# A change to a kernel

A Trainium2 kernel in Tile. Each change is traced through the code before it is run; then its result is given, and at the end why.

## The inputs

From the reference program:

~~~python
D_MODEL = 1024
BATCH = 1
SEQ = 512
DEPTH = 1
GRID_W = 64
CTX_LEN = 256
N_HEADS = 8
N_KV_HEADS = 2
HEAD_DIM = 64
GQA_GROUP = N_HEADS // N_KV_HEADS
ATT_WIDTH = N_HEADS * HEAD_DIM
KV_WIDTH = N_KV_HEADS * HEAD_DIM
CONV_WIDTH = D_MODEL - ATT_WIDTH
CONV_GROUPS = 8
CONV_K = 3
WINDOW = 128
BLOCK = 128
ROPE_THETA = 10000.0
N_EXPERTS = 16
EC_CAPACITY_FACTOR = 2
D_EXPERT = 1024
EPS = 1e-6
IN_WIDTH = ATT_WIDTH + 2 * KV_WIDTH + 3 * CONV_WIDTH
SPLIT_POINTS = [ATT_WIDTH, ATT_WIDTH + KV_WIDTH, ATT_WIDTH + 2 * KV_WIDTH,
                ATT_WIDTH + 2 * KV_WIDTH + CONV_WIDTH, ATT_WIDTH + 2 * KV_WIDTH + 2 * CONV_WIDTH]
DEPTH_2 = 2
N_MIXERS = 2
N_POOL_LAYERS = (DEPTH_2 + 1) // 2
N_MLA_LAYERS = DEPTH_2 // 2
POOL_WINDOWS = (2, 4, 8, 16)
N_POOL_GROUPS = len(POOL_WINDOWS)
POOL_GROUP = D_MODEL // N_POOL_GROUPS
N_HEADS_2 = D_MODEL // 128
QK_NOPE = 128
QK_ROPE = 64
QK_HEAD = QK_NOPE + QK_ROPE
V_HEAD = 128
Q_LORA = 3 * D_MODEL // 4
Q_BLOCK = 128
def setup_inputs(seed=0):
    out = dict(first_inputs(seed))
    for name, value in second_inputs(seed + 1).items():
        if name != "x":
            out[name + "_2"] = value
    return out
def setup_inputs(seed=0):
    import zlib
    import numpy as np
    out = dict(_drawn_inputs(seed))
    spreads = {}
    factors = {'ctx': 3.254,
     'b_ada': 4.1,
     'sink': 8.0,
     'g_ffn': 2.806,
     'mla_q_norm_2': 8.0,
     'mla_kv_norm_2': 7.184,
     'mla_q_head_norm_2': 8.0,
     'mla_k_head_norm_2': 8.0}
    for name, (base, spread) in spreads.items():
        noise = np.random.default_rng([zlib.crc32(name.encode()), seed]).standard_normal(out[name].shape)
        drawn = base * np.exp(spread * noise) if base else spread * noise
        out[name] = __import__('jax').numpy.asarray(drawn.astype(out[name].dtype))
    for name, factor in factors.items():
        out[name] = (out[name] * factor).astype(out[name].dtype)
    return out
~~~

## The kernel

This version passes the check below. Parts that the changes do not touch are left out, as marked.

~~~python
from contextlib import ExitStack
import numpy as np
import concourse.bass as bass
import concourse.tile as tile
from concourse import mybir
from concourse._compat import with_exitstack
F32 = mybir.dt.float32
F32R = mybir.dt.float32r
BF = mybir.dt.bfloat16
I32 = mybir.dt.int32
AF = mybir.ActivationFunctionType
OP = mybir.AluOpType
AX = mybir.AxisListType
PSUM = bass.MemoryType.PSUM
P = 128
D = 1024
S = 512
T = S // P
K = D // P
L = 256
TC = L // P
H = 8
KV = 2
HD = 64
NE = 16
CAP = 64
DE = 1024
EPS = 1e-6
DFF = 2816
FB = DFF // P
H2 = 8
NOPE = 128
ROPE = 64
QK = NOPE + ROPE
QL = 768
KL = 256
NEG = -1.0e30
TWO_PI = 6.283185307179586
# ... lines 39 to 41 left out
PI_LO = 3.1415925
MAGIC = 12582912.0
NR = 4
NU = 4
C_COS, C_SIN, C_INV, C_RCNT, C_CMOD, C_IOTA, C_ID = 0, 128, 384, 416, 432, 433, 497
C_KEEP = C_PREV = 625
C_NEXT, C_SUT, C_SEL, C_END = 753, 881, 1009, 1265
# ... lines 49 to 72 left out
def bands():
    b = np.zeros((P, 4, BANDW), np.float32)
    i, j = np.arange(P)[:, None], np.arange(256)[None, :]
    for g in range(4):
        w = 2 << g
        inside = (j >= i) & (j - i < w)
        b[:, g, P:P + 256] = inside / np.float32(w) - (i == j)
        b[:, g, P + 256:] = inside / np.minimum(j + 1, w).astype(np.float32) - (i == j)
    return b.reshape(P, 4 * BANDW)
def f(ap):
    return ap.bitcast(F32)
class Weights:
    def __init__(self, nc, raw, sp):
        self.nc, self.raw, self.sp = nc, raw, sp
        self.chunks, self.units = [], []
        self.tiles, self.left, self.ready = {}, [], {}
        self.dma_at, self.split_at, self.use_at, self.low = 0, 0, 0, 0
        self.pending_raw = None
        self.look = NU - 2
        self.n = 0
        self.pool_every = 0
    def chunk(self, srcs, shape):
        self.chunks.append((srcs, shape))
        self.left.append(0)
        return len(self.chunks) - 1
    def unit(self, c, pick, raw=False):
        self.units.append((c, pick, raw))
        self.left[c] += 1
    def _dma(self, upto):
        while self.dma_at <= min(upto, len(self.chunks) - 1):
            srcs, shape = self.chunks[self.dma_at]
            n = int(np.prod(shape[1:]))
            t = self.raw.tile([P, 2048], F32, name="wraw", tag="wraw")
            v = t[:, :n]
            if len(shape) == 3:
                v = v.rearrange("p (a b) -> p a b", b=shape[2])
            for p0, p1, ap in srcs:
                self.nc.sync.dma_start(out=v[p0:p1], in_=ap)
            self.tiles[self.dma_at] = v
            self.dma_at += 1
    def _used(self, c):
        self.left[c] -= 1
        while self.low < len(self.left) and self.left[self.low] == 0 and self.low < self.dma_at:
            self.low += 1
        self._dma(self.low + NR - 1)
    def start(self):
        self._dma(NR - 1)
    def _split(self, i):
        c, pick, raw = self.units[i]
        self._dma(c)
        src = pick(self.tiles[c])
# ... lines 124 to 127 left out
        hi = self.sp.tile([P, 1024], F32R, name="whi", tag="whi")[:, :a * b].rearrange("p (a b) -> p a b", b=b)
        lo = self.sp.tile([P, 1024], F32R, name="wlo", tag="wlo")[:, :a * b].rearrange("p (a b) -> p a b", b=b)
        self.nc.scalar.copy(out=hi, in_=src)
# ... lines 131 to 134 left out
    def ahead(self):
        while self.split_at < len(self.units) and self.split_at < self.use_at + self.look:
            if self.units[self.split_at][2] and self.split_at > self.use_at:
                break
            self._split(self.split_at)
            self.split_at += 1
    def next(self):
        if self.pending_raw is not None:
            self._used(self.pending_raw)
            self.pending_raw = None
        i = self.use_at
        if self.split_at <= i:
            self._split(i)
            self.split_at = i + 1
        self.use_at += 1
        self.ahead()
        c, _, raw = self.units[i]
        if raw:
            self.pending_raw = c
        return self.ready.pop(i)
@with_exitstack
def tile_net(ctx, tc, I, out, taps=None):
    nc = tc.nc
    V, A, PE, G = nc.vector, nc.scalar, nc.tensor, nc.gpsimd
    def tap(name, ap):
        if taps is not None and name in taps:
            nc.gpsimd.dma_start(out=taps[name], in_=ap)
    const = ctx.enter_context(tc.tile_pool(name="const", bufs=1))
    raw = ctx.enter_context(tc.tile_pool(name="raw", bufs=NR))
    wsp = ctx.enter_context(tc.tile_pool(name="wsp", bufs=NU))
    big = ctx.enter_context(tc.tile_pool(name="big", bufs=2))
    small = ctx.enter_context(tc.tile_pool(name="small", bufs=8))
    psh = [None, None]
    def open_ps():
        psh[1] = ExitStack()
        psh[0] = psh[1].enter_context(tc.tile_pool(name="ps", bufs=2, space=PSUM))
# ... lines 171 to 174 left out
    W = Weights(nc, raw, wsp)
    def psA():
        return psh[0].tile([P, 1024], F32, name="pA", tag="pA")
    def psB():
        return psh[0].tile([P, 512], F32, name="pB", tag="pB")
    def psC():
        return psh[0].tile([P, 512], F32, name="pC", tag="pC")
    turn = [0]
    def psBC():
        turn[0] ^= 1
        return psB() if turn[0] else psC()
    cst = const.tile([P, C_KEEP], F32, name="cst")
    X = const.tile([P, T, D], F32, name="X")
    Xf = X.rearrange("p t d -> p (t d)")
    nc.scalar.dma_start(out=cst, in_=I["cst"][:, 0:C_KEEP])
    cst2 = Xf[:, 3 * D:3 * D + C_END - C_KEEP]
    nc.scalar.dma_start(out=cst2, in_=I["cst"][:, C_KEEP:C_END])
    ident = cst[:, C_ID:C_ID + P]
    identb = const.tile([P, P], BF, name="identb")
    prevb = const.tile([P, P], BF, name="prevb")
    nextb = const.tile([P, P], BF, name="nextb")
    V.tensor_copy(identb, ident)
    sutb = const.tile([P, P], BF, name="sutb")
    for b_, c0 in ((prevb, C_PREV), (nextb, C_NEXT), (sutb, C_SUT)):
        V.tensor_copy(b_, cst2[:, c0 - C_KEEP:c0 - C_KEEP + P])
    mhalf = const.tile([P, 8], F32, name="mhalf")
    V.memset(mhalf, -0.5)
    def mm3(o, a, b, first, last):
        PE.matmul(o, a[0], b[0], start=first, stop=False)
        PE.matmul(o, a[0], b[1], start=False, stop=False)
        PE.matmul(o, a[1], b[0], start=False, stop=last)
    def split(hi, lo, src, eng=None):
        if eng is V:
            V.tensor_copy(hi, src)
        else:
            A.copy(out=hi, in_=src)
        V.tensor_sub(lo, src, f(hi))
    def rstd_of(ss, n):
        w = ss.shape[1]
        ms = small.tile([P, 8], F32, name="ms", tag="ms")[:, :w]
        r = small.tile([P, 8], F32, name="rstd", tag="rstd")[:, :w]
        G.tensor_scalar(ms, ss, 1.0 / n, EPS, op0=OP.mult, op1=OP.add)
        G.tensor_tensor(out=r, in0=ms, in1=mhalf[:, :w], op=OP.pow)
        return r
    def bcast(pool, row, n, name, tag=None):
        t = pool.tile([P, n], F32, name=name, tag=tag or name)
        nc.gpsimd.dma_start(out=t, in_=row.to_broadcast([P, n]))
        return t
    def row_rstd(pool, src, n, parts=None):
        junk = pool.tile([P, D], BF, name="junk", tag="junk", bufs=1)
        ss = small.tile([P, 8], F32, name="ss", tag="ss")
        A.activation(junk[:, :n], src, AF.Square, accum_out=ss[:, 0:1])
        return rstd_of(ss[:, 0:1], n)
    def norm_rows(pool, src, gain, shift=None, inplace=False):
        n = src.shape[-1]
        r = row_rstd(pool, src, n)
        h = src if inplace else pool.tile([P, D], F32, name="hrow", tag="hrow", bufs=2)[:, :n]
        V.scalar_tensor_tensor(h, src, r, gain, op0=OP.mult, op1=OP.mult)
        if shift is not None:
            V.tensor_add(h, h, shift)
        return h
    def transposed(src, n, put):
        for g in range(0, n, 4):
            m = min(4, n - g)
            p = psBC()
            pv = p[:, :m * P].rearrange("p (a b) -> p a b", b=P)
            for a in range(m):
                PE.transpose(pv[:, a, :], src[:, (g + a) * P:(g + a + 1) * P], ident)
            put(g, m, pv)
    def split_into(dst, t):
        def put(g, m, pv):
            split(dst[0][:, g:g + m, t * P:(t + 1) * P], dst[1][:, g:g + m, t * P:(t + 1) * P], pv)
        return put
    def pair(name="xT", k=K, n=S):
        a = big.tile([P, K * S], F32R, name=name + "h", tag="bigh", bufs=1)[:, :k * n]
        b = big.tile([P, K * S], F32R, name=name + "l", tag="bigl", bufs=1)[:, :k * n]
        return [v.rearrange("p (k n) -> p k n", n=n) for v in (a, b)]
    w_ada, w_in, w_out = I["w_ada"][0], I["w_in"][0], I["w_out"][0]
    def rows(ap, r0, nk, c0, nc_):
        return ap[r0:r0 + nk * P, c0:c0 + nc_].rearrange("(k p) n -> p k n", p=P)
    def plan_ada(j):
        for k0 in (0, 4):
            c = W.chunk([(0, P, rows(w_ada, k0 * P, 4, j * 512, 512))], (P, 4, 512))
            for k in range(4):
                W.unit(c, lambda v, k=k: v[:, k], raw=True)
    def plan_cols(ap, nk, c0, n, per, un):
        for k0 in range(0, nk, per):
            m = min(per, nk - k0)
            c = W.chunk([(0, P, rows(ap, k0 * P, m, c0, n))], (P, m, n))
            for u in range(0, m, un):
                W.unit(c, lambda v, u=u, e=min(m, u + un): v[:, u:e])
    for j in range(4):
        plan_ada(j)
    plan_cols(w_in, K, 512, 256, 8, 4)
    plan_cols(w_in, K, 0, 512, 4, 2)
    for c2 in range(2):
        cs = [W.chunk([(0, P, rows(w_in, 0, K, b0 + c2 * 256, 256))], (P, K, 256)) for b0 in (1280, 1792, 768)]
        for cc in range(2):
            for c in cs:
                W.unit(c, lambda v, cc=cc: v[:, :, cc * P:(cc + 1) * P])
    for j in (4, 5, 6, 7, 8, 9, 10, 11):
        plan_ada(j)
    for k0 in (4, 6, 0, 2):
        if k0 >= 4:
# ... lines 279 to 285 left out
    wg, wu, wd = I["w_gate"][0], I["w_up"][0], I["w_down"][0]
    def plan_rows(ap, n):
        for k0 in range(0, n, 2):
            m = min(2, n - k0)
            c = W.chunk([(0, P, rows(ap, k0 * P, m, 0, D))], (P, m, D))
            for u in range(m):
                W.unit(c, lambda v, u=u: v[:, u:u + 1])
# ... lines 293 to 298 left out
    PARTS = [(0, 8), (8, 15), (15, 22)]
    def plan_ffn(which, i):
        g, u, d = (I[f"ffn{which}_w_{n}_2"][i] for n in ("gate", "up", "down"))
        for f0, f1 in PARTS:
            for fa in range(f0, f1, 2):
                m = min(2, f1 - fa)
                cs = [W.chunk([(0, P, rows(ap, 0, K, fa * P, m * P))], (P, K, m * P)) for ap in (g, u)]
                for a in range(m):
                    for c in cs:
                        W.unit(c, lambda v, a=a: v[:, :, a * P:(a + 1) * P])
            for dh in range(2):
                plan_cols(d[f0 * P:f1 * P], f1 - f0, dh * 512, 512, 4, 2)
# ... lines 311 to 316 left out
    for c0, n in ((0, 384), (384, 384), (768, 320)):
# ... lines 318 to 326 left out
    x_in, ctx_in = I["x"][0], I["ctx"][0]
    mods = ctx.enter_context(ExitStack())
    modp = mods.enter_context(tc.tile_pool(name="modp", bufs=1))
    gt1 = modp.tile([P, D], F32, name="gt1")
    sh2 = modp.tile([P, D], F32, name="sh2")
    A2 = modp.tile([P, D], F32, name="A2")
    gt2 = modp.tile([P, D], F32, name="gt2")
    mix = ExitStack()
    mixp = mix.enter_context(tc.tile_pool(name="mixp", bufs=1))
    ccol = mixp.tile([P, 2, K], F32, name="ccol")
    conv = Xf[:, 0:4 * S].rearrange("p (c s) -> p c s", s=S)
    qT = mixp.tile([P, H, S], F32R, name="qT")
    kTh = mixp.tile([P, KV, L + S], F32R, name="kTh")
    kTl = mixp.tile([P, KV, L + S], F32R, name="kTl")
    Vh = mixp.tile([P, 6, P], F32R, name="Vh")
    Vl = mixp.tile([P, 6, P], F32R, name="Vl")
    sinkb = bcast(mixp, I["sink"], H, "sinkb")
    nsink = mixp.tile([P, H], F32, name="nsink")
    V.tensor_scalar(nsink, sinkb, -1.0, None, op0=OP.mult)
    cw = mixp.tile([P, 4, 3], F32, name="cw")
    for l in range(3):
        nc.gpsimd.dma_start(out=cw[:, :, l], in_=I["conv_w"][0, l:l + 1].rearrange("o (c p) -> p (o c)", p=P))
    st = ExitStack()
    early = st.enter_context(tc.tile_pool(name="early", bufs=1))
    def token_rows(src, t):
        r = early.tile([P, D], F32, name="xrow", tag="xrow", bufs=2)
        nc.gpsimd.dma_start(out=r, in_=src[t * P:(t + 1) * P])
        return r
    crow = early.tile([16, P], F32, name="crow")
    nc.gpsimd.dma_start(out=crow[0:8], in_=I["c"].rearrange("o (k p) -> (o k) p", p=P))
    nc.gpsimd.dma_start(out=crow[8:16], in_=I["c_ctx"].rearrange("(k p) -> k p", p=P))
    A.activation(crow, crow, AF.Silu)
    pc = psC()
    PE.transpose(pc[:, :16], crow, ident[:16, :16])
    V.tensor_copy(ccol.rearrange("p s k -> p (s k)"), pc[:, :16])
    cb = early.tile([P, K, 2, 64], F32, name="cb")
    for s in range(2):
        V.tensor_copy(cb[:, :, s], ccol[:, s, :, None].to_broadcast([P, K, 64]))
    b_ada = I["b_ada"]
# ... lines 366 to 368 left out
    for j in range(4):
# ... lines 370 to 372 left out
        bb = early.tile([P, 512], F32, name="bad", tag="bad", bufs=2)
# ... lines 374 to 377 left out
    Bx, Ax, Bc, Ac = gt1, sh2, A2, gt2
    for s, (b_, a_) in ((1, (Bc, Ac)), (0, (Bx, Ax))):
        sel = cst2[:, C_SEL - C_KEEP + s * P:C_SEL - C_KEEP + (s + 1) * P]
        for j in range(4):
            p = psC()
            PE.matmul(p, sel, mod[:, j], start=True, stop=True)
            A.copy(out=(b_, a_)[j // 2][:, (j % 2) * 512:(j % 2 + 1) * 512], in_=p)
    hcT = qT.rearrange("p h s -> p (h s)").rearrange("p (s k n) -> p s k n", s=2, k=K)
    hcT = [hcT[:, 0], hcT[:, 1]]
    for t in range(TC):
        h = norm_rows(early, token_rows(ctx_in, t), Ac, Bc, inplace=True)
        transposed(h, K, split_into(hcT, t))
    hT = pair("hT")
    for t in range(T):
        h = norm_rows(early, token_rows(x_in, t), Ax, Bx, inplace=True)
        transposed(h, K, split_into(hT, t))
    tap("hT", f(hT[0]))
    def rope1(src, n, t, pool):
        w = n * HD
        t1 = pool.tile([P, 512], F32, name="rp1", tag="rp1", bufs=1)[:, :w]
        t2 = pool.tile([P, 512], F32, name="rp2", tag="rp2", bufs=1)[:, :w]
        sv = src.rearrange("p (h s d) -> p h s d", s=2, d=32)
        v1 = t1.rearrange("p (h s d) -> p h s d", s=2, d=32)
        v2 = t2.rearrange("p (h s d) -> p h s d", s=2, d=32)
        cos = cst[:, C_COS + 32 * t:C_COS + 32 * t + 32]
        sn = cst[:, C_SIN + 64 * t:C_SIN + 64 * t + 64].rearrange("p (s d) -> p s d", s=2)
        V.tensor_mul(v1, sv, cos[:, None, None, :].to_broadcast([P, n, 2, 32]))
        for s in range(2):
            V.tensor_mul(v2[:, :, s], sv[:, :, 1 - s], sn[:, s][:, None, :].to_broadcast([P, n, 32]))
        V.tensor_add(t1, t1, t2)
        return t1
    a0, a1, b0, b1 = psA(), psA(), psB(), psB()
    kvp = [a0[:, 0:256], a0[:, 512:768], a1[:, 0:256], a1[:, 512:768], b0[:, 0:256], b1[:, 0:256]]
    for u in range(2):
        w = W.next()
        for kk in range(4):
            k = u * 4 + kk
            for t in range(T):
                mm3(kvp[t], [x[:, k, t * P:(t + 1) * P] for x in hT], [x[:, kk] for x in w], k == 0, k == K - 1)
            for t in range(TC):
                mm3(kvp[T + t], [x[:, k, t * P:(t + 1) * P] for x in hcT], [x[:, kk] for x in w], k == 0, k == K - 1)
    for b in (4, 5, 0, 1, 2, 3):
        blk = b + 2 if b < 4 else b - 4
        src = kvp[b]
        split(Vh[:, blk], Vl[:, blk], src[:, P:256])
        kpk = early.tile([P, 2, KV, 2, HD], F32R, name="kpk", tag="kpk", bufs=1)
        kr = rope1(src[:, 0:P], KV, b, early) if b < 4 else src[:, 0:P]
        kr = kr.rearrange("p (g d) -> p g d", d=HD)
        for s in range(2):
            A.copy(out=kpk[:, 0, :, s], in_=kr)
        for s in range(2):
            V.tensor_sub(kpk[:, 1, :, s], kr, f(kpk[:, 0, :, s]))
        p = psC()
# ... lines 431 to 434 left out
        pv = p.rearrange("p (s g t) -> p s g t", s=2, g=KV)
        A.copy(out=kTh[:, :, blk * P:(blk + 1) * P], in_=pv[:, 0])
        V.tensor_copy(kTl[:, :, blk * P:(blk + 1) * P], pv[:, 1])
    qp = [psB(), psB(), psC(), psC()]
    for u in range(4):
        w = W.next()
        for kk in range(2):
            k = u * 2 + kk
            for t in range(T):
                mm3(qp[t], [x[:, k, t * P:(t + 1) * P] for x in hT], [x[:, kk] for x in w], k == 0, k == K - 1)
    qks = []
    for t in range(T):
        qr = rope1(qp[t], H, t, early).rearrange("p (h d) -> p h d", d=HD)
        qk = early.tile([P, H, 2, HD], F32R, name="qk", tag="qk", bufs=1)
        A.copy(out=qk[:, :, 0], in_=qr)
        V.tensor_sub(qk[:, :, 1], qr, f(qk[:, :, 0]))
        for g in range(2):
            p = psA()
            pv = p[:, :512].rearrange("p (h t) -> p h t", h=4)
            for h in range(4):
                PE.transpose(pv[:, h], f(qk[:, g * 4 + h]).rearrange("p s d -> p (s d)"), ident)
            (A.copy if g else V.tensor_copy)(out=qT[:, g * 4:g * 4 + 4, t * P:(t + 1) * P], in_=pv)
    for cblk in range(4):
        pa = psA()
        pb = psB() if cblk % 2 else psC()
        for o in (pa[:, 0:512], pa[:, 512:1024], pb):
            w = W.next()
            for k in range(K):
                mm3(o, [x[:, k] for x in w], [x[:, k] for x in hT], k == 0, k == K - 1)
        cg = early.tile([P, S], F32, name="cg", tag="rp1", bufs=1)
        A.copy(out=cg, in_=pa[:, 0:512])
        u_ = early.tile([P, S + 2], F32, name="convu", tag="convu", bufs=1)
        V.memset(u_[:, 0:1], 0.0)
        V.memset(u_[:, S + 1:S + 2], 0.0)
        V.tensor_mul(u_[:, 1:S + 1], pa[:, 512:1024], cg)
        y = early.tile([P, S], F32, name="convy", tag="rp2", bufs=1)
        V.tensor_scalar(y, u_[:, 0:S], cw[:, cblk, 0:1], None, op0=OP.mult)
        V.scalar_tensor_tensor(y, u_[:, 1:S + 1], cw[:, cblk, 1:2], y, op0=OP.mult, op1=OP.add)
        V.scalar_tensor_tensor(y, u_[:, 2:S + 2], cw[:, cblk, 2:3], y, op0=OP.mult, op1=OP.add)
        V.tensor_mul(conv[:, cblk], pb, y)
    tap("conv", conv)
    tap("qT", f(qT))
    tap("kTh", f(kTh))
    st.close()
    st = ExitStack()
    att = st.enter_context(tc.tile_pool(name="att", bufs=2))
    mixT = pair("mixT")
    for cblk in range(4):
        split(mixT[0][:, 4 + cblk], mixT[1][:, 4 + cblk], conv[:, cblk])
    g_ffn = Xf[:, 2 * D:3 * D]
    nc.gpsimd.dma_start(out=g_ffn, in_=I["g_ffn"].to_broadcast([P, D]))
    ada2 = {}
    def ada_chunk(j):
        dst = [gt1, sh2, A2, gt2][(j - 4) // 2][:, (j % 2) * 512:(j % 2 + 1) * 512]
        bb = bcast(att, b_ada[:, j * 512:(j + 1) * 512], 512, "bb", "bb")
        p = psB()
        for k in range(K):
            PE.matmul(p, ccol[:, 0, k:k + 1].to_broadcast([P, P]), W.next(), start=k == 0, stop=k == K - 1)
        V.tensor_add(dst, p, bb)
        if (j - 4) // 2 == 2:
            V.scalar_tensor_tensor(dst, dst, 1.0, g_ffn[:, (j % 2) * 512:(j % 2 + 1) * 512], op0=OP.add, op1=OP.mult)
    def scores(n, g):
        lo, hi = max(0, n - 1), min(T, n + 2)
        nl = (hi - lo) * P
        Pt = att.tile([P, 4, 640], F32, name="Pt", tag="Pt")
        sm = small.tile([P, 5, 4], F32, name="sm", tag="sm", bufs=4)
        for i in range(4):
            h = g * 4 + i
            p = psA()
            q = qT[:, h, n * P:(n + 1) * P]
            for w_, kt in enumerate((kTh, kTl)):
                PE.matmul(p[:, 256:512], q, kt[:, g, 0:L], start=w_ == 0, stop=w_ == 1)
            for w_, kt in enumerate((kTh, kTl)):
                PE.matmul(p[:, 512:512 + nl], q, kt[:, g, L + lo * P:L + hi * P], start=w_ == 0, stop=False)
            ms = ([(0, prevb)] if n > 0 else []) + ([(hi - 1 - lo, nextb)] if n < T - 1 else [])
            for z, (b, mk) in enumerate(ms):
                PE.matmul(p[:, 512 + b * P:512 + (b + 1) * P], identb, mk, start=False, stop=z == len(ms) - 1)
            sv = p[:, 256:512 + nl]
            V.reduce_max(sm[:, 0, i:i + 1], sv, axis=AX.X)
            V.tensor_scalar(sm[:, 1, i:i + 1], sm[:, 0, i:i + 1], -(HD ** -0.5), nsink[:, h:h + 1], op0=OP.mult, op1=OP.min)
            A.activation(Pt[:, i, :L + nl], sv, AF.Exp, bias=sm[:, 1, i:i + 1], scale=HD ** -0.5,
                         accum_out=sm[:, 2, i:i + 1])
        V.tensor_add(sm[:, 3], sm[:, 1], sinkb[:, g * 4:g * 4 + 4])
        A.activation(sm[:, 3], sm[:, 3], AF.Exp)
        V.tensor_add(sm[:, 2], sm[:, 2], sm[:, 3])
        V.reciprocal(sm[:, 4], sm[:, 2])
        for i in range(4):
            V.tensor_scalar(Pt[:, i, :L + nl], Pt[:, i, :L + nl], sm[:, 4, i:i + 1], None, op0=OP.mult)
        return Pt, lo, hi
    def values(n, g, Pt, lo, hi):
        o = psC()
        blks = [0, 1] + list(range(2 + lo, 2 + hi))
        for z, blk in enumerate(blks):
            p = psB()
            for i in range(4):
                PE.transpose(p[:, i * P:(i + 1) * P], Pt[:, i, z * P:(z + 1) * P], ident)
            PT = [att.tile([P, 512], F32R, name=nm, tag=nm, bufs=2) for nm in ("PTh", "PTl")]
            split(PT[0], PT[1], p)
            mm3(o, [Vh[:, blk], Vl[:, blk]], PT, z == 0, z == len(blks) - 1)
        r = slice(g * 64, g * 64 + 64)
        ov = o[r].rearrange("p (i t) -> p i t", i=4)
        split(mixT[0][r, 0:4, n * P:(n + 1) * P], mixT[1][r, 0:4, n * P:(n + 1) * P], ov)
    todo = [(n, g) for n in range(T) for g in range(KV)]
    nxt = scores(*todo[0])
    for z, (n, g) in enumerate(todo):
        cur = nxt
        ada_chunk(4 + z)
# ... lines 542 to 560 left out
    for t in range(T):
        for dh in range(2):
            tmp = att.tile([P, 512], F32, name="tmp", tag="bb")
            c_ = slice(dh * 512, (dh + 1) * 512)
            V.tensor_mul(tmp, accs[2 * t + dh], gt1[:, c_])
            V.tensor_add(X[:, t, c_], X[:, t, c_], tmp)
    tap("x1", X)
# ... lines 568 to 570 left out
    mp = moe.enter_context(tc.tile_pool(name="moep", bufs=1))
    h2 = [mp.tile([P, T, D], F32R, name=n) for n in ("h2h", "h2l")]
    aff = mp.tile([P, T, NE], F32, name="aff")
    slot = mp.tile([P, T, NE], F32, name="slot")
    slotT = mp.tile([NE, S], F32R, name="slotT")
    gcol = mp.tile([P, NE], F32, name="gcol")
    identr = mp.tile([NE, NE], F32R, name="identr")
    V.tensor_copy(identr, ident[:NE, :NE])
    st = ExitStack()
    rp = st.enter_context(tc.tile_pool(name="rp", bufs=1))
    wr = rp.tile([P, K, NE], F32, name="wr")
    nc.gpsimd.dma_start(out=wr, in_=I["w_router"][0].rearrange("(k p) n -> p k n", p=P))
    wrh, wrl = (rp.tile([P, K, NE], F32R, name=n) for n in ("wrh", "wrl"))
    split(wrh, wrl, wr, V)
    h2T = pair("h2T")
    for t in range(T):
        h = norm_rows(rp, X[:, t], A2, sh2)
        transposed(h, K, split_into(h2T, t))
        split(h2[0][:, t], h2[1][:, t], h)
    lg = psB()
    for k in range(K):
        mm3(lg[:NE], [wrh[:, k], wrl[:, k]], [x[:, k] for x in h2T], k == 0, k == K - 1)
    lgs = rp.tile([NE, S], F32, name="lgs")
    A.copy(out=lgs, in_=lg[:NE])
    p = psC()
    lt = p[:, :T * NE].rearrange("p (t e) -> p t e", e=NE)
    for t in range(T):
        PE.transpose(lt[:, t], lgs[:, t * P:(t + 1) * P], ident[:NE, :NE])
    mx = rp.tile([P, T], F32, name="mx")
    V.reduce_max(mx, lt, axis=AX.X)
    V.tensor_sub(aff, lt, mx[:, :, None].to_broadcast([P, T, NE]))
    A.activation(aff, aff, AF.Exp)
    V.reduce_sum(mx, aff, axis=AX.X)
# ... lines 604 to 609 left out
    work = rp.tile([NE, S], F32, name="work")
    V.tensor_copy(work, p[:NE])
    m8 = rp.tile([NE, 8], F32, name="m8")
    for r in range(CAP // 8):
        V.max(out=m8, in_=work)
        V.match_replace(out=work, in_to_replace=m8, in_values=work, imm_value=-1.0)
    V.tensor_scalar(work, work, 0.0, None, op0=OP.is_lt)
    p = psC()
    sv = p[:, :T * NE].rearrange("p (t e) -> p t e", e=NE)
    for t in range(T):
        PE.transpose(sv[:, t], work[:, t * P:(t + 1) * P], ident[:NE, :NE])
    selb = rp.tile([P, T, NE], BF, name="selb")
    self_ = rp.tile([P, T, NE], F32, name="self")
    V.tensor_copy(selb, sv)
    V.tensor_copy(self_, sv)
    onesb = rp.tile([P, P], BF, name="onesb")
# ... lines 626 to 640 left out
    ex = moe.enter_context(tc.tile_pool(name="ex", bufs=2))
    iota = cst[:, C_IOTA:C_IOTA + 64]
    xs_t = {}
    def gather(gr):
        oh = ex.tile([P, T, 4, CAP], F32R, name="oh", tag="oh", bufs=1)
# ... lines 646 to 648 left out
        xs = big.tile([P, K * S], F32R, name="xs", tag=("bigh", "bigl")[gr % 2], bufs=1)
        xs = xs.rearrange("p (k e s c) -> p k e s c", k=K, e=4, s=2)
# ... lines 651 to 672 left out
        xs = xs_t[e // 4]
# ... lines 674 to 688 left out
    def hidden(rows_):
        hx = ex.tile([P, K, 2, CAP], F32R, name="hx", tag="hx")
        for q in range(2):
            tt = []
            for m in range(2):
# ... lines 694 to 697 left out
                lo = ex.tile([P, 4, CAP], F32, name="lo", tag="lo", bufs=1)
                A.copy(out=lo, in_=pv[:, :, 1])
                o = ex.tile([P, 4, CAP], F32, name="o", tag=f"o{m}", bufs=1)
# ... lines 701 to 706 left out
    def down(e, hx):
# ... lines 708 to 717 left out
        Se = ex.tile([P, S], F32R, name="Se", tag="Se")
        V.tensor_scalar(Se, p, cst[:, C_CMOD:C_CMOD + 1], None, op0=OP.is_equal)
        ys = []
        for dh in range(2):
            yt = A2[:, dh * 512:(dh + 1) * 512]
            V.scalar_tensor_tensor(yt, y[dh], gcol[:, e:e + 1], gt2[:, dh * 512:(dh + 1) * 512], op0=OP.mult, op1=OP.mult)
            yh = ex.tile([P, 512], F32R, name="yh", tag="yh", bufs=4)
            yl = ex.tile([P, 512], F32R, name="yl", tag="yl", bufs=4)
# ... lines 726 to 728 left out
    def scatter(items):
        for dh in range(2):
            for t in range(T):
                p = psC()
                n = 0
                for Se, ys in items:
                    for s in range(2):
                        PE.matmul(p, Se[:, t * P:(t + 1) * P], ys[dh][s], start=n == 0, stop=n == 2 * len(items) - 1)
                        n += 1
                c_ = slice(dh * 512, (dh + 1) * 512)
                V.tensor_add(X[:, t, c_], p, X[:, t, c_])
    gather(0)
    W.pool_every = POOL_EVERY
# ... lines 742 to 755 left out
    W.pool_every = 0
# ... lines 757 to 759 left out
    def ffn(pool, gain, last=False, hook=None):
        xT = pair()
        for t in range(T):
            h = norm_rows(pool, X[:, t], gain)
            transposed(h, K, split_into(xT, t))
        def proj(a, m, w, c0, c1):
            for k in range(K):
                mm3(a[:, m * 512 + c0:m * 512 + c1], [x[:, k] for x in w], [x[:, k, c0:c1] for x in xT], k == 0, k == K - 1)
        def hidden_of(a, m, sl):
            if m == 0:
                A.activation(sl, a[:, 0:512], AF.Silu)
                return None
            V.tensor_mul(sl, a[:, 512:1024], sl)
            hh = pool.tile([P, S], F32R, name="hh", tag="hh", bufs=8)
            hl = pool.tile([P, S], F32R, name="hl", tag="hl", bufs=8)
            split(hh, hl, sl)
            return hh, hl
        for f0, f1 in PARTS:
# ... lines 778 to 782 left out
            if f0 == 0:
# ... lines 784 to 789 left out
                for j, a in enumerate(aa):
                    sl = pool.tile([P, S], F32, name="sl", tag="sl", bufs=2)
# ... lines 792 to 796 left out
            for fb in range(fb, f1):
                a = psA()
                sl = pool.tile([P, S], F32, name="sl", tag="sl", bufs=2)
# ... lines 800 to 822 left out
    def pool_consts(pool):
        scale = bcast(pool, I["pool_scale_2"][0:1], D, "pscale")
        bh = pool.tile([P, 4, BANDW], F32R, name="bh")
        bl = pool.tile([P, 4, 256], F32R, name="bl")
        for g in range(4):
            bf = pool.tile([P, BANDW], F32, name="bf", tag="bf", bufs=1)
            nc.gpsimd.dma_start(out=bf, in_=I["band"][:, g * BANDW:(g + 1) * BANDW])
            A.copy(out=bh[:, g], in_=bf)
            V.tensor_sub(bl[:, g], bf[:, 384:640], f(bh[:, g, 384:640]))
        return scale, bh, bl
    def pool_mixer(pool, gain, scale, bh, bl):
# ... lines 834 to 836 left out
        wph, wpl = (pool.tile([P, 8, 256], F32R, name=n) for n in ("wph", "wpl"))
        split(wph, wpl, c)
        hn = [pool.tile([P, T, D], F32R, name=n) for n in ("hnh", "hnl")]
# ... lines 840 to 868 left out
    def mla_tables(pool):
        st = ExitStack()
        lp = st.enter_context(tc.tile_pool(name="tab", bufs=1))
        gqh = bcast(lp, I["mla_q_head_norm_2"], QK, "gqh")
        gkh = bcast(lp, I["mla_k_head_norm_2"], QK, "gkh")
        posi = lp.tile([P, T], I32, name="posi")
        nc.gpsimd.dma_start(out=posi, in_=I["positions_2"].rearrange("o (t p) -> p (o t)", p=P))
        pos = lp.tile([P, T], F32, name="pos")
        V.tensor_copy(pos, posi)
        ang = lp.tile([P, T, 32], F32, name="ang")
        for t in range(T):
            V.tensor_scalar(ang[:, t], cst[:, C_INV:C_INV + 32], pos[:, t:t + 1], None, op0=OP.mult)
        cs = lp.tile([P, T, 32], F32, name="cs")
        sn = lp.tile([P, T, 2, 32], F32, name="sn")
        for o, q, off in ((cs, 0.25, TWO_PI / 4), (sn[:, :, 1], 0.0, 0.0)):
            n = lp.tile([P, T, 32], F32, name="nturn", tag="nturn", bufs=2)
            r = lp.tile([P, T, 32], F32, name="rang", tag="rang", bufs=2)
# ... lines 886 to 896 left out
        cg, sg = [], []
        for nm, gn in (("q", gqh), ("k", gkh)):
            c_ = pool.tile([P, T, 2, 32], F32, name="cg" + nm)
            s_ = pool.tile([P, T, 2, 32], F32, name="sg" + nm)
# ... lines 901 to 906 left out
        gcol = pool.tile([P, 1], F32, name="gcolqk")
        gqk = lp.tile([P, NOPE], F32, name="gqk")
# ... lines 909 to 914 left out
    def mla(pool, gain, cg, sg, gcol):
        st = ExitStack()
        lp = st.enter_context(tc.tile_pool(name="lat", bufs=1))
# ... lines 918 to 923 left out
        lat = lp.tile([P, T, QL + KL + ROPE], F32, name="lat")
        for j, (c0, n) in enumerate(((0, 384), (384, 384), (768, 320))):
# ... lines 926 to 941 left out
        kpe = pool.tile([P, T, ROPE], F32, name="kpe")
        kss = pool.tile([P, T], F32, name="kss")
        for t in range(T):
# ... lines 945 to 947 left out
            def put(g, m, pv, t=t):
                split(cT[0][:, 6:8, t * P:(t + 1) * P], cT[1][:, 6:8, t * P:(t + 1) * P], pv)
            transposed(h2_, 2, put)
            pe = lat[:, t, QL + KL:]
            junk = lp.tile([P, ROPE], F32, name="jk", tag="jk")
            A.activation(junk, pe, AF.Square, accum_out=kss[:, t:t + 1])
        def rope2(pe, which, n, pool_, r):
            o = pool_.tile([P, T, n, ROPE], F32, name="ro", tag="ro", bufs=1)
            V.tensor_mul(o, pe, cg[which].rearrange("p t s d -> p t (s d)")[:, :, None, :].to_broadcast([P, T, n, ROPE]))
            for s in range(2):
                V.tensor_mul(r[:, :, :, s * 32:(s + 1) * 32], pe[:, :, :, (1 - s) * 32:(2 - s) * 32],
                             sg[which][:, :, s][:, :, None, :].to_broadcast([P, T, n, 32]))
            V.tensor_add(o, o, r)
            return o
        tmp = lp.tile([P, T, 1, ROPE], F32, name="rt")
# ... lines 963 to 967 left out
        ap = st.enter_context(tc.tile_pool(name="mha", bufs=1))
        mps = st.enter_context(tc.tile_pool(name="mps", bufs=1, space=PSUM))
        def bank(tag):
            return mps.tile([P, 512], F32, name="m" + tag, tag=tag, bufs={"s": 3, "t": 2, "o": 1, "p": 2}[tag])
        zero = ap.tile([P, P], F32, name="zero")
        V.memset(zero, 0.0)
        SC = QK ** -0.5
        def project_q(hp):
            qn = ap.tile([P, T, 2, QK], F32, name="qn", tag="qn", bufs=1)
            junk = ap.tile([P, QK], BF, name="jq", tag="jq", bufs=1)
            ss = small.tile([P, T, 2], F32, name="hss", tag="hss", bufs=4)
# ... lines 979 to 989 left out
            rq = small.tile([P, T, 2], F32, name="rq", tag="rq", bufs=4)
            V.tensor_scalar(rq.rearrange("p t h -> p (t h)"), r, SC, None, op0=OP.mult)
            kp = ap.tile([P, T, 2, ROPE], F32, name="kp", tag="kp", bufs=1)
            qp = rope2(qn[:, :, :, NOPE:QK], 0, 2, ap, kp)
            yield qn, qp, kp, rq
        def project_kv(hp, qs):
            qn, qp, kp, rq = qs
            kn = ap.tile([P, T, 2, NOPE], F32, name="kn", tag="kn", bufs=1)
            junk = ap.tile([P, QK], BF, name="jq", tag="jq", bufs=1)
            v = [[ap.tile([P, T, P], F32R, name=n, tag=n, bufs=3) for n in ("vh", "vl")] for _ in range(2)]
            ss = small.tile([P, T, 2], F32, name="hss", tag="hss", bufs=4)
# ... lines 1001 to 1018 left out
        def prepare(qs, ks):
# ... lines 1020 to 1022 left out
            for h in range(2):
# ... lines 1024 to 1026 left out
                qd = [ap.tile([P, S], F32R, name="qn" + z, tag="qn" + z, bufs=NPB) for z in "hl"]
# ... lines 1028 to 1031 left out
            for src, nm in ((qp, "qp"), (kp, "kp")):
# ... lines 1033 to 1035 left out
                d = [ap.tile([P, S], F32R, name=nm + z, tag=nm + z, bufs=PEB) for z in "hl"]
# ... lines 1037 to 1039 left out
            for h in range(2):
# ... lines 1041 to 1043 left out
                kd = [ap.tile([P, S], F32R, name="kn" + z, tag="kn" + z, bufs=NPB) for z in "hl"]
# ... lines 1045 to 1048 left out
        def probs(hd):
            qd, kd, qpe, kpe_, v, rq = hd
            Ps = []
            for n in range(T):
# ... lines 1053 to 1062 left out
                sm = small.tile([P, 4], F32, name="sm2", tag="sm2", bufs=8)
                V.reduce_max(sm[:, 0:1], p[:, :nk], axis=AX.X)
                V.tensor_scalar(sm[:, 1:2], sm[:, 0:1], rq[:, n:n + 1], -1.0, op0=OP.mult, op1=OP.mult)
                Pt = ap.tile([P, nk], F32, name=f"Pt{n}", tag=f"Pt{n}", bufs=2)
# ... lines 1067 to 1071 left out
        def attend(hd, Ps):
            v = hd[4]
            o = bank("o")
            for kb in range(T):
# ... lines 1076 to 1080 left out
                PT = [ap.tile([P, S], F32R, name=nm, tag=nm, bufs=2) for nm in ("PT2h", "PT2l")]
# ... lines 1082 to 1084 left out
            d = [ap.tile([P, S], F32R, name="oT" + z, tag="oT" + z, bufs=2) for z in "hl"]
            split(d[0], d[1], o)
            return d
        def wout(os_, ws):
            for t in range(T):
                for dh in range(2):
                    p = bank("p")
                    c_ = slice(dh * 512, (dh + 1) * 512)
                    for h in range(2):
                        mm3(p, [x[:, t * P:(t + 1) * P] for x in os_[h]], [x[:, 0, c_] for x in ws[h]], h == 0, h == 1)
                    V.tensor_add(X[:, t, c_], p, X[:, t, c_])
        g = project_q(0)
        for _ in range(T):
# ... lines 1098 to 1119 left out
    gains = ctx.enter_context(tc.tile_pool(name="gains", bufs=2, side="right"))
    def load_gain(row):
        return bcast(gains, row, D, "gain")
    gfin = load_gain(I["g_final"].rearrange("(o d) -> o d", o=1))
    gain = load_gain(I["ffn1_norm_2"][0:1])
    with tc.tile_pool(name="pmc", bufs=1) as pmc:
        with tc.tile_pool(name="f10", bufs=1) as p_:
# ... lines 1127 to 1134 left out
        with tc.tile_pool(name="pm", bufs=1) as p_:
# ... lines 1136 to 1138 left out
    with tc.tile_pool(name="ml", bufs=1) as ml:
        with tc.tile_pool(name="f20", bufs=1) as p_:
# ... lines 1141 to 1146 left out
        nxt, gain = gain, load_gain(I["ffn2_norm_2"][1:2])
        mla(ml, nxt, *mcs)
    tap("y5", X)
    with tc.tile_pool(name="f21", bufs=1) as p_:
        ffn(p_, gain, last=True)
MANUAL = False
BANDW = 640
PEB = 1
NPB = 2
POOL_EVERY = 8
_INS = ["x", "c", "ctx", "c_ctx", "w_ada", "b_ada", "g_mix", "w_in", "conv_w", "sink", "w_out", "g_ffn", "w_router",
# ... lines 1158 to 1161 left out
def kernel(**inputs):
# ... lines 1163 to 1166 left out
    for name in _INS:
        a = np.ascontiguousarray(inputs[name])
        arrays[f"in_{name}_dram"] = a
        aps[name] = nc.dram_tensor(f"in_{name}_dram", a.shape, mybir.dt.from_np(a.dtype), kind="ExternalInput").ap()
    for name, a in (("cst", constants()), ("band", bands())):
        arrays[f"in_{name}_dram"] = a
        aps[name] = nc.dram_tensor(f"in_{name}_dram", a.shape, F32, kind="ExternalInput").ap()
    out = nc.dram_tensor("out_0_dram", (1, S, D), F32, kind="ExternalOutput").ap()
# ... lines 1175 to 1179 left out
~~~

## The check

Each version is built for the chip and then run in the instruction-level simulator with its race detector on. The run must end, and the outputs must be finite and agree with the reference within bounds. A version can fail by a data race, a semaphore race, a deadlock, NaN or inf, wrong values, a read of memory that it has not written, or a refusal by the build. The simulator fills memory that was never written with NaN and refuses most reads of bytes that still belong to an earlier tile. Tile gives a tile its slot at its first write; tiles of one tag take their slots in the order in which the code first writes them, while other ready work may be reordered; a deadlock over slots is found when the kernel is built.

## Change 1, to the kernel above

~~~diff
--- before.py
+++ after.py
@@ -186,7 +186,11 @@
     cst = const.tile([P, C_KEEP], F32, name="cst")
     X = const.tile([P, T, D], F32, name="X")
     Xf = X.rearrange("p t d -> p (t d)")
+    crow = const.tile([16, P], F32, name="crow")
+    nc.scalar.dma_start(out=crow[0:8], in_=I["c"].rearrange("o (k p) -> (o k) p", p=P))
+    nc.scalar.dma_start(out=crow[8:16], in_=I["c_ctx"].rearrange("(k p) -> k p", p=P))
     nc.scalar.dma_start(out=cst, in_=I["cst"][:, 0:C_KEEP])
+    A.activation(crow, crow, AF.Silu)
     cst2 = Xf[:, 3 * D:3 * D + C_END - C_KEEP]
     nc.scalar.dma_start(out=cst2, in_=I["cst"][:, C_KEEP:C_END])
     ident = cst[:, C_ID:C_ID + P]
@@ -225,10 +229,10 @@
         ss = small.tile([P, 8], F32, name="ss", tag="ss")
         A.activation(junk[:, :n], src, AF.Square, accum_out=ss[:, 0:1])
         return rstd_of(ss[:, 0:1], n)
-    def norm_rows(pool, src, gain, shift=None, inplace=False):
+    def norm_rows(pool, src, gain, shift=None, inplace=False, bufs=2):
         n = src.shape[-1]
         r = row_rstd(pool, src, n)
-        h = src if inplace else pool.tile([P, D], F32, name="hrow", tag="hrow", bufs=2)[:, :n]
+        h = src if inplace else pool.tile([P, D], F32, name="hrow", tag="hrow", bufs=bufs)[:, :n]
         V.scalar_tensor_tensor(h, src, r, gain, op0=OP.mult, op1=OP.mult)
         if shift is not None:
             V.tensor_add(h, h, shift)
@@ -263,7 +267,7 @@
             c = W.chunk([(0, P, rows(ap, k0 * P, m, c0, n))], (P, m, n))
             for u in range(0, m, un):
                 W.unit(c, lambda v, u=u, e=min(m, u + un): v[:, u:e])
-    for j in range(4):
+    for j in range(6):
         plan_ada(j)
     plan_cols(w_in, K, 512, 256, 8, 4)
     plan_cols(w_in, K, 0, 512, 4, 2)
@@ -272,7 +276,7 @@
         for cc in range(2):
             for c in cs:
                 W.unit(c, lambda v, cc=cc: v[:, :, cc * P:(cc + 1) * P])
-    for j in (4, 5, 6, 7, 8, 9, 10, 11):
+    for j in (6, 7, 8, 9):
         plan_ada(j)
     for k0 in (4, 6, 0, 2):
         if k0 >= 4:
@@ -283,6 +287,8 @@
         c = W.chunk(srcs, (P, 2, D))
         for u in range(2):
             W.unit(c, lambda v, u=u: v[:, u:u + 1])
+    for j in (10, 11):
+        plan_ada(j)
     wg, wu, wd = I["w_gate"][0], I["w_up"][0], I["w_down"][0]
     def plan_rows(ap, n):
         for k0 in range(0, n, 2):
@@ -340,22 +346,15 @@
     kTl = mixp.tile([P, KV, L + S], F32R, name="kTl")
     Vh = mixp.tile([P, 6, P], F32R, name="Vh")
     Vl = mixp.tile([P, 6, P], F32R, name="Vl")
-    sinkb = bcast(mixp, I["sink"], H, "sinkb")
+    sinkb = mixp.tile([P, H], F32, name="sinkb")
     nsink = mixp.tile([P, H], F32, name="nsink")
-    V.tensor_scalar(nsink, sinkb, -1.0, None, op0=OP.mult)
     cw = mixp.tile([P, 4, 3], F32, name="cw")
-    for l in range(3):
-        nc.gpsimd.dma_start(out=cw[:, :, l], in_=I["conv_w"][0, l:l + 1].rearrange("o (c p) -> p (o c)", p=P))
     st = ExitStack()
     early = st.enter_context(tc.tile_pool(name="early", bufs=1))
     def token_rows(src, t):
         r = early.tile([P, D], F32, name="xrow", tag="xrow", bufs=2)
         nc.gpsimd.dma_start(out=r, in_=src[t * P:(t + 1) * P])
         return r
-    crow = early.tile([16, P], F32, name="crow")
-    nc.gpsimd.dma_start(out=crow[0:8], in_=I["c"].rearrange("o (k p) -> (o k) p", p=P))
-    nc.gpsimd.dma_start(out=crow[8:16], in_=I["c_ctx"].rearrange("(k p) -> k p", p=P))
-    A.activation(crow, crow, AF.Silu)
     pc = psC()
     PE.transpose(pc[:, :16], crow, ident[:16, :16])
     V.tensor_copy(ccol.rearrange("p s k -> p (s k)"), pc[:, :16])
@@ -382,16 +381,29 @@
             p = psC()
             PE.matmul(p, sel, mod[:, j], start=True, stop=True)
             A.copy(out=(b_, a_)[j // 2][:, (j % 2) * 512:(j % 2 + 1) * 512], in_=p)
+    ctx_rows = [token_rows(ctx_in, t) for t in range(TC)]
+    nc.gpsimd.dma_start(out=sinkb, in_=I["sink"].to_broadcast([P, H]))
+    V.tensor_scalar(nsink, sinkb, -1.0, None, op0=OP.mult)
+    for l in range(3):
+        nc.gpsimd.dma_start(out=cw[:, :, l], in_=I["conv_w"][0, l:l + 1].rearrange("o (c p) -> p (o c)", p=P))
     hcT = qT.rearrange("p h s -> p (h s)").rearrange("p (s k n) -> p s k n", s=2, k=K)
     hcT = [hcT[:, 0], hcT[:, 1]]
     for t in range(TC):
-        h = norm_rows(early, token_rows(ctx_in, t), Ac, Bc, inplace=True)
+        h = norm_rows(early, ctx_rows[t], Ac, Bc, inplace=True)
         transposed(h, K, split_into(hcT, t))
     hT = pair("hT")
     for t in range(T):
         h = norm_rows(early, token_rows(x_in, t), Ax, Bx, inplace=True)
         transposed(h, K, split_into(hT, t))
     tap("hT", f(hT[0]))
+    pg1 = psA()
+    for j in range(2):
+        for k in range(K):
+            PE.matmul(pg1[:, j * 512:(j + 1) * 512], ccol[:, 0, k:k + 1].to_broadcast([P, P]), W.next(),
+                      start=k == 0, stop=k == K - 1)
+        bb = early.tile([P, 512], F32, name="bad", tag="bad", bufs=2)
+        nc.gpsimd.dma_start(out=bb, in_=b_ada[:, (4 + j) * 512:(5 + j) * 512].to_broadcast([P, 512]))
+        V.tensor_add(gt1[:, j * 512:(j + 1) * 512], pg1[:, j * 512:(j + 1) * 512], bb)
     def rope1(src, n, t, pool):
         w = n * HD
         t1 = pool.tile([P, 512], F32, name="rp1", tag="rp1", bufs=1)[:, :w]
@@ -406,16 +418,13 @@
             V.tensor_mul(v2[:, :, s], sv[:, :, 1 - s], sn[:, s][:, None, :].to_broadcast([P, n, 32]))
         V.tensor_add(t1, t1, t2)
         return t1
-    a0, a1, b0, b1 = psA(), psA(), psB(), psB()
-    kvp = [a0[:, 0:256], a0[:, 512:768], a1[:, 0:256], a1[:, 512:768], b0[:, 0:256], b1[:, 0:256]]
-    for u in range(2):
-        w = W.next()
-        for kk in range(4):
-            k = u * 4 + kk
-            for t in range(T):
-                mm3(kvp[t], [x[:, k, t * P:(t + 1) * P] for x in hT], [x[:, kk] for x in w], k == 0, k == K - 1)
-            for t in range(TC):
-                mm3(kvp[T + t], [x[:, k, t * P:(t + 1) * P] for x in hcT], [x[:, kk] for x in w], k == 0, k == K - 1)
+    ws = [W.next(), W.next()]
+    a0 = psA()
+    kvp = [psB()[:, 0:256], psB()[:, 0:256], psC()[:, 0:256], psC()[:, 0:256], a0[:, 0:256], a0[:, 512:768]]
+    for xs, outs in ((hcT, kvp[T:]), (hT, kvp[:T])):
+        for k in range(K):
+            for t, o in enumerate(outs):
+                mm3(o, [x[:, k, t * P:(t + 1) * P] for x in xs], [x[:, k % 4] for x in ws[k // 4]], k == 0, k == K - 1)
     for b in (4, 5, 0, 1, 2, 3):
         blk = b + 2 if b < 4 else b - 4
         src = kvp[b]
@@ -427,7 +436,7 @@
             A.copy(out=kpk[:, 0, :, s], in_=kr)
         for s in range(2):
             V.tensor_sub(kpk[:, 1, :, s], kr, f(kpk[:, 0, :, s]))
-        p = psC()
+        p = psA()[:, 0:512]
         for s in range(2):
             for g in range(KV):
                 i = s * KV + g
@@ -435,7 +444,8 @@
         pv = p.rearrange("p (s g t) -> p s g t", s=2, g=KV)
         A.copy(out=kTh[:, :, blk * P:(blk + 1) * P], in_=pv[:, 0])
         V.tensor_copy(kTl[:, :, blk * P:(blk + 1) * P], pv[:, 1])
-    qp = [psB(), psB(), psC(), psC()]
+    a0, a1 = psA(), psA()
+    qp = [a0[:, 0:512], a0[:, 512:1024], a1[:, 0:512], a1[:, 512:1024]]
     for u in range(4):
         w = W.next()
         for kk in range(2):
@@ -455,23 +465,23 @@
                 PE.transpose(pv[:, h], f(qk[:, g * 4 + h]).rearrange("p s d -> p (s d)"), ident)
             (A.copy if g else V.tensor_copy)(out=qT[:, g * 4:g * 4 + 4, t * P:(t + 1) * P], in_=pv)
     for cblk in range(4):
-        pa = psA()
-        pb = psB() if cblk % 2 else psC()
-        for o in (pa[:, 0:512], pa[:, 512:1024], pb):
+        p3 = []
+        for _ in range(3):
+            p3.append(psBC())
             w = W.next()
             for k in range(K):
-                mm3(o, [x[:, k] for x in w], [x[:, k] for x in hT], k == 0, k == K - 1)
+                mm3(p3[-1], [x[:, k] for x in w], [x[:, k] for x in hT], k == 0, k == K - 1)
         cg = early.tile([P, S], F32, name="cg", tag="rp1", bufs=1)
-        A.copy(out=cg, in_=pa[:, 0:512])
+        A.copy(out=cg, in_=p3[0])
         u_ = early.tile([P, S + 2], F32, name="convu", tag="convu", bufs=1)
         V.memset(u_[:, 0:1], 0.0)
         V.memset(u_[:, S + 1:S + 2], 0.0)
-        V.tensor_mul(u_[:, 1:S + 1], pa[:, 512:1024], cg)
+        V.tensor_mul(u_[:, 1:S + 1], p3[1], cg)
         y = early.tile([P, S], F32, name="convy", tag="rp2", bufs=1)
         V.tensor_scalar(y, u_[:, 0:S], cw[:, cblk, 0:1], None, op0=OP.mult)
         V.scalar_tensor_tensor(y, u_[:, 1:S + 1], cw[:, cblk, 1:2], y, op0=OP.mult, op1=OP.add)
         V.scalar_tensor_tensor(y, u_[:, 2:S + 2], cw[:, cblk, 2:3], y, op0=OP.mult, op1=OP.add)
-        V.tensor_mul(conv[:, cblk], pb, y)
+        V.tensor_mul(conv[:, cblk], p3[2], y)
     tap("conv", conv)
     tap("qT", f(qT))
     tap("kTh", f(kTh))
@@ -484,10 +494,10 @@
     g_ffn = Xf[:, 2 * D:3 * D]
     nc.gpsimd.dma_start(out=g_ffn, in_=I["g_ffn"].to_broadcast([P, D]))
     ada2 = {}
-    def ada_chunk(j):
+    def ada_chunk(j, att, alt=False):
         dst = [gt1, sh2, A2, gt2][(j - 4) // 2][:, (j % 2) * 512:(j % 2 + 1) * 512]
         bb = bcast(att, b_ada[:, j * 512:(j + 1) * 512], 512, "bb", "bb")
-        p = psB()
+        p = psC() if alt else psB()
         for k in range(K):
             PE.matmul(p, ccol[:, 0, k:k + 1].to_broadcast([P, P]), W.next(), start=k == 0, stop=k == K - 1)
         V.tensor_add(dst, p, bb)
@@ -538,7 +548,8 @@
     nxt = scores(*todo[0])
     for z, (n, g) in enumerate(todo):
         cur = nxt
-        ada_chunk(4 + z)
+        if z % 2 == 0:
+            ada_chunk(6 + z // 2, att)
         if z + 1 < len(todo):
             nxt = scores(*todo[z + 1])
         values(n, g, *cur)
@@ -563,7 +574,7 @@
             tmp = att.tile([P, 512], F32, name="tmp", tag="bb")
             c_ = slice(dh * 512, (dh + 1) * 512)
             V.tensor_mul(tmp, accs[2 * t + dh], gt1[:, c_])
-            V.tensor_add(X[:, t, c_], X[:, t, c_], tmp)
+            G.tensor_tensor(out=X[:, t, c_], in0=X[:, t, c_], in1=tmp, op=OP.add)
     tap("x1", X)
     st.close()
     mix.close()
@@ -583,15 +594,16 @@
     wrh, wrl = (rp.tile([P, K, NE], F32R, name=n) for n in ("wrh", "wrl"))
     split(wrh, wrl, wr, V)
     h2T = pair("h2T")
+    h2f = []
     for t in range(T):
-        h = norm_rows(rp, X[:, t], A2, sh2)
-        transposed(h, K, split_into(h2T, t))
-        split(h2[0][:, t], h2[1][:, t], h)
-    lg = psB()
-    for k in range(K):
-        mm3(lg[:NE], [wrh[:, k], wrl[:, k]], [x[:, k] for x in h2T], k == 0, k == K - 1)
+        h2f.append(norm_rows(rp, X[:, t], A2, sh2, bufs=4))
+        transposed(h2f[t], K, split_into(h2T, t))
     lgs = rp.tile([NE, S], F32, name="lgs")
-    A.copy(out=lgs, in_=lg[:NE])
+    for c0 in (0, 256):
+        lg = psBC()
+        for k in range(K):
+            mm3(lg[:NE, 0:256], [wrh[:, k], wrl[:, k]], [x[:, k, c0:c0 + 256] for x in h2T], k == 0, k == K - 1)
+        A.copy(out=lgs[:, c0:c0 + 256], in_=lg[:NE, 0:256])
     p = psC()
     lt = p[:, :T * NE].rearrange("p (t e) -> p t e", e=NE)
     for t in range(T):
@@ -613,6 +625,11 @@
     for r in range(CAP // 8):
         V.max(out=m8, in_=work)
         V.match_replace(out=work, in_to_replace=m8, in_values=work, imm_value=-1.0)
+    for t in range(T):
+        A.copy(out=h2[0][:, t], in_=h2f[t])
+        G.tensor_tensor(out=h2[1][:, t], in0=h2f[t], in1=f(h2[0][:, t]), op=OP.subtract)
+    for j in (10, 11):
+        ada_chunk(j, rp)
     V.tensor_scalar(work, work, 0.0, None, op0=OP.is_lt)
     p = psC()
     sv = p[:, :T * NE].rearrange("p (t e) -> p t e", e=NE)
~~~

### Trace

1. The diff, in order.
 - `crow` moves to `const`; its loads move to the scalar queue and its Silu moves up.
 - `norm_rows` gets `bufs`.
 - Weight plan: ada 0–5 first, 6–9 before `w_out`, 10–11 after it.
 - `sinkb` and `cw` loads move after the modulation rows; `ctx_rows` is preloaded (tag `xrow`).
 - `pg1` (pA) computes `gt1`.
 - k/v accumulators go to pB, pC and one pA; the `kpk` transposes go to pA; q accumulators go to two pA tiles.
 - Conv uses three `psBC` tiles per block.
 - `ada_chunk` takes a pool; chunks 6–9 run on even `z`.
 - The `X` add goes to GpSimd.
 - Router: four `hrow` buffers, logits in two halves, `h2` split later, `ada_chunk(10)` and `ada_chunk(11)` after `match_replace`.

2. `crow`: 512 bytes per partition in `const`. The two DMAs fill rows 0–7 and 8–15, Silu rewrites all 16 rows, and `PE.transpose(pc[:, :16], crow, ...)` reads them. Tile orders the scalar DMAs before the activation. Closed.

3. Weight order. Printed uses are ada 0–3, then `pg1` with 4 and 5 (16 `W.next()` calls), two k/v units, four q units, twelve conv units, then `ada_chunk(6 + z // 2, att)` at z=0, 2, 4, 6, giving 6, 7, 8, 9. The `w_out` use is left out, but the old plan put it after all eight chunks, hence after the call at z=7. Chunks 10 and 11 follow in plan and in use. The order agrees.

4. Does `ws = [W.next(), W.next()]` exhaust `wsp`? With `look = NU - 2 = 2`, the second call leaves units 0 and 1 in use and 2 and 3 split: four `whi` and four `wlo`, with `bufs=NU=4`. The next call splits unit 4, which waits for unit 0, whose matmuls all precede and need nothing later. Closed.

5. Do two `ctx_rows` and then x rows jam `xrow`? TC=2 and bufs=2. x row 0 waits for the transposes of ctx row 0, and these need `Ac` and `Bc`, already written. `sinkb` is loaded before `nsink` reads it; `cw` is loaded before conv. `gt1` served as `Bx` until the last x row; the `pg1` add is a tracked overwrite after those reads.

6. PSUM for k/v: pB twice, pC twice, and `a0` halves at columns 0 and 512, which lie in separate banks. Each bank has one open group with its own `start`. At b=4, `p` takes the second pA slot; at b=5 another pA tile gets that slot after the `kTh` and `kTl` copies, or `a0` later. No cycle.

7. The q accumulators occupy both pA slots, and the t=0 transposes need one. `a0` holds q for t=0 and t=1, so can t=1 be roped before the t=0 transpose? `rope1` for t=1 needs `rp1`, which is free once `qk` of t=0 is written; neither needs pA. Ready work may be reordered past the blocked `qT` copy, so `a0` frees. g=0 and g=1 may both use that freed slot since slots come from a free pool; t=2 and t=3 then free `a1`. Closed.

8. Conv: block 0 takes C or B alternately, three tiles; four slots exist over pB and pC. Block 1 waits only for block 0's evacuation, which needs nothing of block 1. Each [P,512] tile is one bank. Closed.

9. `G.tensor_tensor(out=X..., in1=tmp)` and the later subtract have only SBUF operands. The Trainium skill's PSUM page bars GpSimd only from PSUM, so by that page both are legal. The `h2f` list holds four `hrow` tiles with `bufs=4`, all alive until the late split. Logits halves 0:256 and 256:512 fill `lgs`. `rp` grows by two `hrow` tiles and `bb`; the total cannot be formed because lines are left out.

10. `ada_chunk(j, rp)` for j=10, 11: who owns each operand? `gt2` is in `modp`, alive; `bb` is in `rp`, alive; `p = psB()`. The stationary operand is `ccol[:, 0, k:k + 1]`, allocated by `ccol = mixp.tile([P, 2, K], F32, name="ccol")`. The diff leaves that line alone.

11. Is `mixp` still open there? After `tap("x1", X)` come `st.close()` and `mix.close()`, and only later `moep` and `rp` open. In the old code every `ada_chunk` ran before the close. So 16 matmuls now read `ccol` after its pool is gone, on every schedule.

12. Could `moep` miss those bytes? The long-lived pools before it are about: X 16 KiB, `raw` 4×8=32, `wsp` 2×4×4=32, `big` 2×16=32, `modp` 16, plus `cst`. `mixp` is about 34 KiB (qT 16, kTh and kTl 12, Vh and Vl 6). `moep` has two `h2` tiles of 16 KiB each, and `rp` has 16 KiB of `hrow` alone. Keeping `mixp` beside them would exceed about 208 KiB, so the freed region is meant to be reused.

13. What follows from late reads? Tile makes a release for each tile that depends on all of its accessors. `ccol`'s release then waits for the matmuls of chunk 11. Writes of later tiles over that region (`h2`, `aff`) wait for the release. Can the chunk 10 matmuls go first? Their pB tile comes in tag order after the pB tiles that `transposed(h2f[t], ...)` and the logits write. The pB tile of the `aff` transposes also comes before theirs and needs `aff`, and the `aff` and `h2` writes that take `moep` bytes are themselves held. So the release waits on chunk 11, chunk 11 waits on pB order, and pB waits on tiles that want the released space: a cycle.

14. Could it instead appear as a read of another tile's bytes? If the close releases `ccol` at once, `h2` or a neighbour overwrites it and the matmul reads foreign data. Which form appears depends on how the close is treated, but release after all accessors points to the cycle, found while the kernel is built.

15. Forecast: the other places close. The certain fault is `ccol` read after `mix.close()`. A deadlock over slots comes first in rank; a read of another tile's bytes is the alternative.

Verdict before the run: it deadlocks (chance of passing: 4 in 100).

### Result

The version deadlocked.

~~~text
DeadlockException: Deadlock detected!
Tile wraw_2692 (needed by I-2693, InstDMACopy from kernel.py::110) is waiting for a slot of tag 'wraw' (without tag= or offset=, a tile's tag is its name) of pool 'raw' (bufs=4); all of that tag's slots are held by wraw_2220, wraw_2254, wraw_2312, wraw_2370.
Tile bb_2699 (needed by I-2700, InstDMACopy from kernel.py::225) is waiting for a slot of tag 'bb' (without tag= or offset=, a tile's tag is its name) of pool 'rp' (bufs=1); all of that tag's slots are held by bb_2685.
If the tiles on a line above must be live at the same time, raise bufs= for their tag or give some of them another tag.
  line 1192, in kernel: with tile.TileContext(nc) as tc:
~~~

## Trying a fix

Steps 11 and 13 found it. `bb_2685` is likely chunk 10's row and `bb_2699` chunk 11's; the four held `wraw` tiles are likely those two chunks' weights. Neither frees before chunk 10's matmuls, which read `ccol` after `mix.close()`. It needs a longer-lived pool: `modp`, which also holds `gt2`.

~~~diff
--- before.py
+++ after.py
@@ -340,5 +340,5 @@
     mix = ExitStack()
     mixp = mix.enter_context(tc.tile_pool(name="mixp", bufs=1))
-    ccol = mixp.tile([P, 2, K], F32, name="ccol")
+    ccol = modp.tile([P, 2, K], F32, name="ccol")
     conv = Xf[:, 0:4 * S].rearrange("p (c s) -> p c s", s=S)
     qT = mixp.tile([P, H, S], F32R, name="qT")
~~~

No tile of `moep` or `rp` then lies on the bytes of `ccol`, so the router can fill and free its pB tiles, chunk 10 runs, and one `bb` slot suffices for chunk 11. `modp` grows by 64 bytes per partition, which stay taken during the expert part, whose left-out tiles cannot be totalled. No other printed `mixp` tile is read after the close. A left-out reader or a wrong value hidden by the build failure is the remaining risk. Chance of passing: 85 in 100.

The patched version passed the check.

The pass confirms the lifetime fault and that 64 more bytes in `modp` fit; the patched version was not run on a chip. It cures the fault for the check and adds no wait. It gives up only those bytes while `modp` stays open, and no part of the change. `const` is also open there, but it would hold the 64 bytes through the later layers too, whose left-out tiles cannot be totalled. The run does not show which write waited for `ccol`'s bytes.

## Why change 1 failed

A closed pool's space goes to later pools only once the readers of its tiles are done, so a reader placed behind work that needs that space cannot be reached. The rule comes from the order of the code and from Tile's releases, which depend on all accessors. Before the change every `ada_chunk` ran before `mix.close()`, and that protected the same matmuls.

On a chip. The build stops while the instructions are being ordered, so no program exists and nothing reaches a chip.

The trace in hindsight. Steps 10, 11 and 13 decided it. Step 13's "pB tile comes in tag order" as the link is a guess: the message does not name pB, and the exact closing edge is not shown. Step 14's alternative, a read of foreign bytes, is settled against by the deadlock.

Step 7's "both pA slots" for q and step 8's conv tiles close, as the patched version keeps them. Step 12's claim that keeping `mixp` "would exceed about 208 KiB" holds on its own figures: 128 KiB of long-lived pools, 34 of `mixp`, 32 of `h2` and 16 of `hrow` make 210 KiB before `cst`, and the parts left out can only add to it. Step 9's space total stayed open; the patched version settles that it fits.

To carry over. When a change moves a call past the close of a pool, list every tile the called helper reads, closures included, and check that each one's pool is still open there; a late reader can hold the freed space that earlier work needs.
